# A change to a kernel

A Trainium2 kernel in raw Bass. Each change is traced through the code before it is run; then its result is given, and at the end why.

## The inputs

From the reference program:

~~~python
D_MODEL = 1024
BATCH = 1
SEQ = 512
DEPTH = 2
HEAD_DIM = 64
N_HEADS = 16
DIL_WINDOWS = (128, 512, 2048)
DIL_RATES = (1, 4, 16)
N_DIL = 3
N_KV_HEADS = 2
CMP_STRIDE = 16
CMP_LEN = 32
CMP_HIDDEN = 128
SEL_BLOCK = 64
N_SELECT = 16
SLIDE_WINDOW = 512
D_FF = 2816
Q_BLOCK = 128
ROPE_THETA = 10000.0
EPS = 1e-6
DEPTH_2 = 1
D_MIX = D_MODEL
D_LRU = D_MIX // 2
D_CONV = D_MIX - D_LRU
LRU_HEADS = 8
LRU_HEAD_DIM = D_LRU // LRU_HEADS
LRU_CONV_WIDTH = 4
LRU_C = 8.0
LRU_A_MIN = 0.9
LRU_A_MAX = 0.999
CONV_GROUPS = 8
CONV_GROUP_DIM = D_CONV // CONV_GROUPS
CONF_KERNEL = 31
PEER_HEADS = 8
PEER_N_KEYS = 128
PEER_N_EXPERTS = PEER_N_KEYS ** 2
PEER_D_QUERY = 256
PEER_HALF = PEER_D_QUERY // 2
PEER_TOPK = 16
PEER_BLOCK = 128
_drawn_inputs = setup_inputs
def setup_inputs(seed=0):
    out = dict(first_inputs(seed))
    for name, value in second_inputs(seed + 1).items():
        if name != "x":
            out[name + "_2"] = value
    return out
def setup_inputs(seed=0):
    import zlib
    import numpy as np
    out = dict(_drawn_inputs(seed))
    spreads = {}
    factors = {'a_q_gain': 6.881,
     'a_k_gain': 7.149,
     'kv_norm_g': 4.644,
     'kv_k_gain': 8.0,
     'b_q_gain': 8.0,
     'lru_b_rg_2': 36.591,
     'lru_b_ig_2': 7.661,
     'conf_norm_g_2': 13.964,
     'conf_norm_b_2': 15.289,
     'beta_lru_2': 17.473,
     'beta_conv_2': 18.682,
     'ffn_norm_g_2': 15.642,
     'final_norm_g_2': 8.694,
     'mix_norm_g_2': 2.744}
    for name, (base, spread) in spreads.items():
        noise = np.random.default_rng([zlib.crc32(name.encode()), seed]).standard_normal(out[name].shape)
        drawn = base * np.exp(spread * noise) if base else spread * noise
        out[name] = __import__('jax').numpy.asarray(drawn.astype(out[name].dtype))
    for name, factor in factors.items():
        out[name] = (out[name] * factor).astype(out[name].dtype)
    return out
~~~

## The kernel

This version passes the check below. Parts that the changes do not touch are left out, as marked.

~~~python
import concourse.bass as bass
import numpy as np
from concourse import mybir
from contextlib import ExitStack
F32 = mybir.dt.float32
F32R = mybir.dt.float32r
BF16 = mybir.dt.bfloat16
U32 = mybir.dt.uint32
ALU = mybir.AluOpType
ACT = mybir.ActivationFunctionType
AX = mybir.AxisListType
P = 128
T = 512
D = 1024
KT = D // P
# ... lines 16 to 21 left out
SLAB = 2048
NB = T // P
SLABS = dict(ffn00=33, qkv=36, awo=4, ffn01=33, wkv=3, ffn10=33, wq=4, bwo=4, ffn11=33,
             win=8, wout=4, peer=136)
FIRST, _n = {}, 0
for _k, _v in SLABS.items():
# ... lines 28 to 34 stand in the diff
    COL[_k] = _n
    _n += _v
N_COLS = _n
class Kit:
    pass
def scratch(k, ctx, name, shape, dt=F32):
    k.made += 1
    return ctx.enter_context(k.nc.sbuf_tensor(f"{name}_{k.made}", shape, dt))
def signals(k, ctx, prefix, names):
    made = {n: ctx.enter_context(k.nc.semaphore(prefix + n)) for n in names}
    ctx.callback(lambda: [k.nc.gpsimd.sem_clear(sem) for sem in made.values()])
    return made
def two_step(eng, count, body, start=0):
    pairs = count // 2
    if pairs > 1:
        with eng.Fori(0, pairs) as i:
# ... lines 51 to 63 left out
def split_hi(k, i, c):
    if isinstance(i, int) and i * 2 + c >= N_SLABS:
        return
    k.nc.scalar.wait_ge(k.raw_in[c % 2], 16 * (i + c // 2 + 1))
    k.nc.scalar.wait_ge(k.slab_used, 2 * i + c + 1)
    k.nc.scalar.activation(k.whi[:, c % 2, :], k.raw[:, c % 2, :], ACT.Copy).then_inc(k.hi_in, 1)
def split_lo(k, i, c):
    if isinstance(i, int) and i * 2 + c >= N_SLABS:
        return
    nc = k.nc
    nc.vector.wait_ge(k.hi_in, 2 * i + c + 1)
    nc.vector.tensor_tensor(k.wlo[:, c % 2, :], k.raw[:, c % 2, :], k.whi[:, c % 2, :].bitcast(F32),
                            ALU.subtract).then_inc(k.raw_free, 1)
def slab_ready(k, i, c):
    k.nc.tensor.wait_ge(k.raw_free, 2 * i + c + 3)
def mm3(k, out, slot, col, rhs_hi, rhs_lo, start, stop, m=P):
    mm = k.nc.tensor.matmul
    hi, lo = k.whi[:, slot, col:col + m], k.wlo[:, slot, col:col + m]
# ... lines 82 to 84 left out
def mm3_moving(k, out, x_hi, x_lo, slot, col, n, start, stop):
    mm = k.nc.tensor.matmul
    hi, lo = k.whi[:, slot, col:col + n], k.wlo[:, slot, col:col + n]
    mm(out, x_hi, hi, start=start, stop=False)
    mm(out, x_hi, lo, start=False, stop=False)
    return mm(out, x_lo, hi, start=False, stop=stop)
# ... lines 91 to 137 stand in the diff
        ve.wait_ge(self.s["read"], groups)
        for g in range(self.base, self.base + groups):
            m = k.mod[:, 8 * g:8 * g + 8]
            if g in (9, 10):
                if g == 10:
                    ins = ve.scalar_tensor_tensor(k.gain[:, 48:56], m, 1.0, col(k, "kv_g", 0, 8), ALU.add, ALU.mult)
# ... lines 144 to 146 left out
            at = 24 * l + 8 * sub
            if kind == 1:
                ins = ve.scalar_tensor_tensor(k.gain[:, at:at + 8], m, 1.0, col(k, "norm_g", at, 8), ALU.add, ALU.mult)
            if kind == 2:
                ins = ve.tensor_scalar(k.gate[:, at:at + 8], m, 1.0, 1.0 if sub == 1 else 0.5, ALU.add, ALU.mult)
        ins.then_inc(self.s["cols"], 1)
# ... lines 153 to 205 stand in the diff
SUM_BANK = 7
def norm_square(k, act, n, t, ring):
    act.wait_ge(k.n["h"], KT * k.norms + n + 1)
    if n > 1:
        act.wait_ge(k.n["summed"], KT * k.norms + n - 1)
    k.nc.scalar.activation(ring[:, n % 2, :], k.h[:, t, :], ACT.Square).then_inc(k.n["sq"], 1)
def norm_sum(k, pe, n, ring):
    pe.wait_ge(k.n["sq"], KT * k.norms + n + 1)
    for b in range(NB):
        last = k.nc.tensor.matmul(bank(k, SUM_BANK, 1, b), ring[:, n % 2, b * P:(b + 1) * P], k.ones[:, 0:1],
                                  start=n == 0 and b == 0, stop=n == KT - 1 and b == NB - 1)
    last.then_inc(k.n["summed"], 1)
def norm_warm(k, act):
    k.nc.scalar.activation(k.r4[:, 2, 0:1], k.ident[:, 0:1], ACT.Sqrt)
# ... lines 220 to 222 left out
def norm_rinv(k, ve):
    V = k.nc.vector
    ve.wait_ge(k.n["summed"], KT * k.norms + KT)
    V.tensor_scalar(k.r4[:, 0, :], bank(k, SUM_BANK, NB), 1.0 / D, EPS, ALU.mult, ALU.add).then_inc(k.n["mean"], 1)
    ve.wait_ge(k.n["std"], k.norms + 1)
    V.reciprocal(k.r4[:, 1, :], k.r4[:, 0, :]).then_inc(k.n["r4"], 1)
# ... lines 229 to 231 left out
        last = k.nc.tensor.matmul(bank(k, rb, P, b * P), k.r4[:, 1, b:b + 1].to_broadcast([P, P]), k.ident[:],
                                  start=True, stop=True)
    last.then_inc(k.n["r"], 1)
def norm_high(k, act, stage, shift, between=None):
    for t in range(KT):
        act.wait_ge(k.n["scaled"], KT * k.heads + t + 1)
        k.nc.scalar.activation(k.xh[:, t, :], stage[:, t % 2, :], ACT.Identity,
                               bias=0.0 if shift is None else shift[:, t:t + 1]).then_inc(k.n["hi"], 1)
        if t == 2 and between:
            between()
def norm_low(k, ve, stage, gain, shift, rb, permuted=False, between=None):
# ... lines 243 to 264 left out
def stage_ffn(k, name, norm, gate, d=None, ada_base=None):
# ... lines 266 to 270 left out
    with ExitStack() as ctx:
# ... lines 272 to 274 left out
        ada = None
        if ada_base is not None:
            ada = Ada(k, ctx, ada_base)
        silu_ready, prod_ready, hid_hi, hid_lo, y_ready = signals(
            k, ctx, "ffn_", ("silu", "prod", "hid_hi", "hid_lo", "y")).values()
        blk = ctx.enter_context(nc.Block(no_gpsimd_drain=True))
        def up_steps(eng, body):
            with eng.Fori(0, 3) as i:
                for c in range(6):
                    body(3 * i, c, i)
            for c in range(18, n_in):
                body(0, c, None)
        @blk.sync
        def _(sp):
            two_step(sp, n_in + n_out, lambda i, c: load_slab(k, sp, i, c), f + 2)
# ... lines 290 to 296 stand in the diff
                act.wait_ge(k.slab_used, 2 * i + f + c + 3)
                act.wait_ge(hid_lo, 2 * i + c + 1)
                nc.scalar.activation(sil[:, c % 2, :], bank(k, c % 2), ACT.Silu).then_inc(silu_ready, 1)
                act.wait_ge(prod_ready, 2 * i + c + 3)
                nc.scalar.activation(hh[:, bass.ds(2 * i + c, 1), :], sil[:, c % 2:c % 2 + 1, :],
# ... lines 302 to 307 stand in the diff
            for n, m in enumerate(LAST):
                norm_square(k, act, n, m, sil)
            norm_std(k, act)
        @blk.vector
        def _(ve):
            ve.sem_inc(prod_ready, 2)
            ve.sem_inc(hid_lo, 2)
            if ada:
                ada.credit(ve)
            def up(i, c, it):
                making = ada is not None and it is not None
                if making:
                    for m in MINIS[c % 3]:
                        ada.add(it, KT * (c // 3) + m)
                ve.wait_ge(silu_ready, 2 * i + c + 1)
                nc.vector.tensor_tensor(sil[:, c % 2, :], sil[:, c % 2, :], bank(k, 2 + c % 2),
                                        ALU.mult).then_inc(prod_ready, 1)
                ve.wait_ge(hid_hi, 2 * i + c + 1)
                nc.vector.tensor_tensor(hl[:, bass.ds(2 * i + c, 1), :], sil[:, c % 2:c % 2 + 1, :],
                                        hh[:, bass.ds(2 * i + c, 1), :].bitcast(F32), ALU.subtract).then_inc(hid_lo, 1)
                if making and c % 3 == 2:
# ... lines 329 to 334 stand in the diff
            two_step(ve, n_out - 1, lambda i, c: split_lo(k, i, c), f + n_in + 2)
            if ada:
                ve.wait_ge(ada.s["cols"], 1)
            for n, m in enumerate(LAST):
                if n < KT - 1:
                    ve.wait_ge(y_ready, n + 1)
# ... lines 341 to 344 left out
            norm_rinv(k, ve)
        @blk.tensor
        def _(pe):
            def up(i, c, it, first=False):
                slab_ready(k, i, f + c)
                pe.wait_ge(prod_ready, 2 * i + c + 1)
                for kt, half in ([(kt, half) for kt in range(KT) for half in range(2)] if first else
                                 [(kt, half) for half in range(2) for kt in range(KT)]):
                        if first:
                            norm_tile(k, pe, kt)
# ... lines 355 to 364 stand in the diff
            with pe.Fori(0, 2) as i:
                for c in range(6):
                    up(3 * i + 3, c, i + 1)
            for c in range(18, n_in):
                up(0, c, None)
            def down(i, c, first=False, last_one=False):
                slab_ready(k, i, f + n_in + c)
# ... lines 372 to 379 stand in the diff
                        t = bass.ds(4 * i + 2 * c + r, 1)
                        last = mm3(k, bank(k, m), (f + n_in + c) % 2, r * D + m * P,
                                   hh[:, t, :].rearrange("p a t -> p (a t)"), hl[:, t, :].rearrange("p a t -> p (a t)"),
                                   first and r == 0, last_one and r == 1)
                    if last_one:
# ... lines 385 to 392 left out
            down(0, 0, first=True)
# ... lines 394 to 397 left out
def bank(k, b, n=T, at=0):
    return k.ps[:, b * T + at:b * T + at + n]
# ... lines 400 to 407 left out
def stage_project_dilated(k, d, hf, norm, qkT, vt, mask):
    nc = k.nc
    f = FIRST["qkv"] + 18 * hf
    with ExitStack() as ctx:
        def sb(name, shape, dt=F32):
            return scratch(k, ctx, name, shape, dt)
# ... lines 414 to 420 left out
        blk = ctx.enter_context(nc.Block(no_gpsimd_drain=True))
        def wait_proj(eng, g, c, r):
            if r < NB - 1:
                eng.wait_ge(s["proj"], 9 * g + 3 * c + r + 1)
            else:
                eng.wait_ge(k.slab_used, 6 * g + f + 2 * c + 1 + 3)
        @blk.sync
        def _(sp):
            sp.dma_start(rope[:], d["rope_perm"]).then_inc(s["const"], 16)
            sp.dma_start(gains[:], d["gains"][:, 0:6, :]).then_inc(s["const"], 16)
# ... lines 431 to 437 left out
        def _(pe):
            pe.sem_inc(s["tr"], 4)
# ... lines 440 to 474 left out
        def _(act):
            act.sem_inc(s["trc"], 4)
# ... lines 477 to 494 left out
        def _(ve):
            V = nc.vector
            ve.sem_inc(s["freed"], 4)
            if hf == 0:
                norm_low(k, ve, rot, norm[0], norm[1], SUM_BANK, permuted=True)
            ve.wait_ge(s["const"], 32)
# ... lines 501 to 536 left out
def stage_attend_dilated(k, d, hf, qkT, vt, mask):
    nc = k.nc
    with ExitStack() as ctx:
        def sb(name, shape, dt=F32):
            return scratch(k, ctx, name, shape, dt)
# ... lines 542 to 548 left out
        blk = ctx.enter_context(nc.Block(no_gpsimd_drain=True))
# ... lines 550 to 555 left out
        def _(gp):
            nc.gpsimd.memset(qs[HD:P, 0], 0.0).then_inc(s["zero"], 1)
            nc.gpsimd.memset(qs[0:HD, 1], 0.0).then_inc(s["zero"], 1)
            gp.sem_inc(s["staged"], 2)
            with gp.Fori(1, 4) as hp:
                for h2 in range(2):
                    gp.wait_ge(s["scores"], 8 * hp + 4 * (h2 + 1))
# ... lines 563 to 565 left out
        def _(pe):
            pe.sem_inc(s["scores"], 8)
            pe.sem_inc(s["tr"], 4)
            pe.sem_inc(s["pv"], 2)
# ... lines 570 to 572 left out
            with pe.Fori(0, 4) as hp:
                def scores(v):
# ... lines 575 to 577 left out
                    for g in range(3):
# ... lines 579 to 581 left out
                        at, n = (0, T) if g == 0 else (T + (g - 1) * P, P)
# ... lines 583 to 593 left out
                def values(v):
                    h2, rq = divmod(v, NB)
                    pe.wait_ge(s["ptc"], 16 * hp + 2 * v + 4)
                    pe.wait_ge(s["o"], 8 * hp + v + 3)
                    for j in range(6):
                        g, r = (0, j) if j < 4 else (j - 3, rq)
                        last = nc.tensor.matmul(bank(k, 6 + v % 2, HD), pt[:, v % 2, j * P:(j + 1) * P],
                                                vt[:, g, r, bass.ds(hp * P + h2 * HD, HD)], start=j == 0, stop=j == 5)
                    last.then_inc(s["pv"], 1)
# ... lines 603 to 611 left out
        def _(act):
            act.sem_inc(s["ptc"], 2)
            rows, src = queries(1, 0)
            nc.scalar.activation(qs[rows, 1, :, :], src, ACT.Copy).then_inc(s["first1"], 1)
            with act.Fori(0, 4) as hp:
                def exps(v):
                    act.wait_ge(s["masked"], 8 * hp + v + 3)
                    act.wait_ge(s["o"], 8 * hp + v + 1)
                    nc.scalar.activation(sm[:, v % 2, :], sm[:, v % 2, :], ACT.Exp, scale=HD ** -0.5,
                                         bias=st[:, v % 4, 2:3], accum_out=st[:, v % 4, 3:4]).then_inc(s["exp"], 1)
# ... lines 622 to 633 left out
        def _(ve):
            V = nc.vector
            ve.sem_inc(s["masked"], 2)
            ve.sem_inc(s["o"], 4)
            rows, src = queries(0, 0)
            V.tensor_copy(qs[rows, 0, :, :], src).then_inc(s["first0"], 1)
            with ve.Fori(0, 4) as hp:
                def masked(v):
# ... lines 642 to 644 left out
                    ve.sem_inc(s["turn"], 1)
# ... lines 646 to 668 left out
def stage_out_projection(k, name, gate, permuted=False, attention=True):
    nc = k.nc
    f = FIRST[name]
    with ExitStack() as ctx:
        ring = scratch(k, ctx, "norm_ring", [P, 2, T])
        out = lambda m: bank(k, (m + SUM_BANK) % KT)
        s = signals(k, ctx, "op_", ("tr", "hi", "lo", "h_back", "y"))
        blk = ctx.enter_context(nc.Block(no_gpsimd_drain=True))
# ... lines 677 to 750 left out
def stage_shared_kv(k, d, mod):
    nc = k.nc
    f = FIRST["wkv"]
    NC = 31
    with ExitStack() as ctx:
        def sb(name, shape, dt=F32):
            return scratch(k, ctx, name, shape, dt)
# ... lines 758 to 769 left out
        blk = ctx.enter_context(nc.Block(no_gpsimd_drain=True))
# ... lines 771 to 774 left out
        def _(sp):
            for dst, src in ((w1[:], d["phi_w1"]), (w2[:], d["phi_w2"]), (pos[:], d["cmp_pos"]),
                             (rope[:], d["rope_nat"]), (gains[:], d["gains"][:, 7:10, :])):
                sp.dma_start(dst, src).then_inc(s["const"], 16)
# ... lines 779 to 790 left out
        def _(pe):
# ... lines 792 to 799 left out
            for c in (1, 2):
# ... lines 801 to 809 left out
                if c == 1:
                    pe.wait_ge(s["const"], 80)
# ... lines 812 to 838 left out
        def _(act):
# ... lines 840 to 844 left out
            for c in (1, 2):
# ... lines 846 to 850 left out
                if c == 1:
                    act.wait_ge(s["ph1"], 1)
                    for i in range(2):
                        nc.scalar.activation(hid[:, 2 * i:2 * i + 2, :].rearrange("p h c -> p (h c)"),
                                             bank(k, 6, 2 * NC, i * 64), ACT.Silu).then_inc(s["hid"], 1)
# ... lines 856 to 869 left out
        def _(ve):
            V = nc.vector
            norm_low(k, ve, ct, mod[0], mod[1], SUM_BANK, between=lambda: split_lo(k, 0, f + 1))
            ve.wait_ge(s["const"], 80)
# ... lines 874 to 923 left out
def stage_project_nsa(k, d, norm, qT, gates, kT, vn, kcT, vc):
    nc = k.nc
    f = FIRST["wq"]
    with ExitStack() as ctx:
        def sb(name, shape, dt=F32):
            return scratch(k, ctx, name, shape, dt)
# ... lines 930 to 936 left out
        blk = ctx.enter_context(nc.Block(no_gpsimd_drain=True))
        @blk.sync
        def _(sp):
            for dst, src in ((rope[:], d["rope_nat"]), (gains[:], d["gains"][:, 6:7, :]), (wg[:], d["w_gate"])):
                sp.dma_start(dst, src).then_inc(s["const"], 16)
# ... lines 942 to 990 left out
        def _(act):
# ... lines 992 to 998 left out
            act.wait_ge(s["const"], 48)
# ... lines 1000 to 1047 left out
def stage_attend_nsa(k, d, qT, gates, kT, vn, kcT, vc):
    nc = k.nc
    NC, U = 31, 4 * NB * 3
    with ExitStack() as ctx:
        def sb(name, shape, dt=F32):
            return scratch(k, ctx, name, shape, dt)
# ... lines 1054 to 1064 left out
        blk = ctx.enter_context(nc.Block(no_gpsimd_drain=True))
# ... lines 1066 to 1072 left out
        def _(sp):
            sp.dma_start(causal[:], d["mask_causal"]).then_inc(s["const"], 16)
            sp.dma_start(mcmp[:], d["mask_cmp"]).then_inc(s["const"], 16)
        @blk.gpsimd
        def _(gp):
            with gp.Fori(0, 4) as jp:
                for hd in range(4):
                    gp.wait_ge(s["scores"], U * jp + 12 * (hd + 1))
# ... lines 1081 to 1089 left out
        def _(pe):
# ... lines 1091 to 1094 left out
            with pe.Fori(0, 4) as jp:
                def scores(u):
# ... lines 1097 to 1101 left out
                    at, w_ = (kv * 32, 32) if br == 0 else ((2 * (br - 1) + kv) * T, n)
# ... lines 1103 to 1114 left out
                def values(u):
                    hd, b, br, n = unit(u)
                    kv = hd // 2
                    pe.wait_ge(s["ptc"], U * jp + u + 4)
                    if br == 0:
                        pe.wait_ge(s["o"], 16 * jp + u // 3 + 1)
                    out = bank(k, 6 + (u // 3) % 2, HD, br * HD)
                    for j, (at, w_) in enumerate(blocks(n)):
                        rhs = vc[:, kv, :] if br == 0 else vn[:, br - 1, j, kv * HD:(kv + 1) * HD]
                        last = nc.tensor.matmul(out, pt[0:w_, u % 3, at:at + P], rhs, start=j == 0, stop=at + w_ == n)
                    last.then_inc(s["pv"], 1)
# ... lines 1126 to 1135 left out
        def _(act):
# ... lines 1137 to 1143 left out
            with act.Fori(0, 4) as jp:
                def exps(u):
# ... lines 1146 to 1149 left out
                    nc.scalar.activation(sm[:, u % 3, 0:n], sm[:, u % 3, 0:n], ACT.Exp, scale=HD ** -0.5,
                                         bias=mx[:, u % 3, 1:2],
                                         accum_out=den[:, (u // 3) % 2, u % 3:u % 3 + 1]).then_inc(s["exp"], 1)
                def copies(u):
                    n = unit(u)[3]
                    rows, cols = (NC, P) if n == NC else (P, n)
# ... lines 1156 to 1273 left out
            act.sem_inc(s["read"], 2)
# ... lines 1275 to 1304 left out
def stage_mixer(k, d, norm):
    nc = k.nc
    with ExitStack() as ctx:
        z = scratch(k, ctx, "mx_z", [P, 16, T])
        y = scratch(k, ctx, "mx_y", [P, 8, T])
        with ExitStack() as conv:
            glu = scratch(k, conv, "cv_glu", [P, 4, T + 2 * MARGIN])
            acc = scratch(k, conv, "cv_acc", [P, 4, T])
# ... lines 1313 to 1383 left out
def stage_lru_branch(k, d, z, y):
    nc = k.nc
    with ExitStack() as ctx:
# ... lines 1387 to 1412 left out
        def _(act):
# ... lines 1414 to 1416 left out
            for dr in range(2):
                if dr == 1:
                    act.wait_ge(s["h"], 1)
                for j in range(2):
                    for t in range(4):
                        act.wait_ge(s["mm"], 8 * dr + 4 * j + t + 1)
                        nc.scalar.activation((r if j == 0 else i_)[:, t, :], bank(k, 4 * j + t), ACT.Sigmoid,
                                             bias=col(k, "b_rg" if j == 0 else "b_ig", 4 * dr + t)).then_inc(s["gate"], 1)
# ... lines 1425 to 1433 left out
        def _(ve):
# ... lines 1435 to 1440 left out
                V.tensor_scalar(xc[:, t, :], xp[:, t, 0:T], col(k, "lconv_w", t), col(k, "lconv_b", t),
                                ALU.mult, ALU.add).then_inc(s["tap"], 1)
# ... lines 1443 to 1445 left out
                    V.scalar_tensor_tensor(xc[:, t, :], xp[:, t, tap:tap + T], col(k, "lconv_w", 4 * tap + t),
                                           xc[:, t, :], ALU.mult, ALU.add).then_inc(s["tap"], 1)
            n = [0]
            def step(ins):
                n[0] += 1
                ins.then_inc(s["lam"], 1)
                ve.wait_ge(s["lam"], n[0])
            ve.wait_ge(s["ex"], 2)
            e, q, q2, acc, m = (ls[:, j, :] for j in (1, 2, 3, 4, 5))
# ... lines 1455 to 1463 left out
            step(V.tensor_scalar(m, col(k, "lam", 0, 8), 0.0, 8.0, ALU.min, ALU.mult))
# ... lines 1465 to 1495 left out
def stage_two_norms(k, d, y):
# ... lines 1497 to 1499 left out
    with ExitStack() as ctx:
# ... lines 1501 to 1504 left out
        blk = ctx.enter_context(nc.Block(no_gpsimd_drain=True))
# ... lines 1506 to 1519 left out
        def _(pe):
            pe.wait_ge(s["sum"], len(ADDS))
# ... lines 1522 to 1531 left out
        def _(ve):
            V = nc.vector
            for n, (first, t) in enumerate(ADDS):
# ... lines 1535 to 1539 left out
                if n < 2:
                    V.scalar_tensor_tensor(sums[:, half, :], sq[:, first, :], EPS * T / P, sq[:, t, :], ALU.add, ALU.add)\
                        .then_inc(s["sum"], 1)
                else:
                    ve.wait_ge(s["sum"], n - 1)
                    V.tensor_tensor(sums[:, half, :], sums[:, half, :], sq[:, t, :], ALU.add).then_inc(s["sum"], 1)
# ... lines 1546 to 1564 left out
AT_V = 8 + N_U
PLAIN = (14, 15, 16)
SPREAD_AT = 17
TAIL_AT = SPREAD_AT + 32
def peer_order(pq, u):
    made = [pq[0]]
# ... lines 1571 to 1573 left out
def stage_peer(k, d, norm, out):
# ... lines 1575 to 1577 left out
    with ExitStack() as ctx:
        def into(stack):
            return lambda name, shape, dt=F32: scratch(k, stack, name, shape, dt)
        sb = into(ctx)
# ... lines 1582 to 1617 left out
        blk = ctx.enter_context(nc.Block(no_gpsimd_drain=True))
# ... lines 1619 to 1629 left out
        def _(sp):
            sp.dma_start(keys[:], d["keys"]).then_inc(s["const"], 16)
            sp.dma_start(iota[:], d["iota"]).then_inc(s["const"], 16)
            sp.dma_start(gain[:], d["fin_g"]).then_inc(s["const"], 16)
# ... lines 1634 to 1640 left out
        def _(gp):
            def store_act(h, j):
                gp.wait_ge(s["ug"], 4 * h + 2 * j + 2 + 4)
                gp.dma_start(k.act_dram[bass.ds(2 * h + j, 1), :, :].rearrange("a p n -> (a p) n"),
                             ge[:, j % 2].rearrange("p c t -> p (c t)")).then_inc(s["act_out"], 16)
                gp.wait_ge(s["act_out"], 32 * h + 16 * j + 16)
                gp.sem_inc(s["act_free"], 1)
            def store_gates(i, c):
                gp.wait_ge(s["g"], 16 * i + 8 * c + 8 + 4)
                gp.dma_start(k.g_dram[bass.ds(2 * i + c, 1), :, :].rearrange("a p n -> (a p) n"),
                             g[:, c].rearrange("p i t -> p (i t)")).then_inc(s["g_out"], 16)
                gp.wait_ge(s["g_out"], 32 * i + 16 * c + 16)
                gp.sem_inc(s["g_free"], 1)
            def load_act(h, j):
                if not (isinstance(h, int) and 2 * h + j < 2):
                    gp.wait_ge(s["prod"], 4 * h + 2 * j - 2)
                gp.dma_start(ai[:, j % 2].rearrange("p c t -> p (c t)"),
                             k.act_dram[bass.ds(2 * h + j, 1), :, :].rearrange("a p n -> (a p) n")).then_inc(a_in[j % 2], 16)
            def load_gates(i, c):
                if not (isinstance(i, int) and 2 * i + c < 2):
                    gp.wait_ge(s["prod"], 8 * i + 4 * c - 4)
# ... lines 1662 to 1664 left out
            gp.sem_inc(s["act_free"], 2)
            gp.sem_inc(s["g_free"], 2)
# ... lines 1667 to 1689 left out
        def query(pe, i, c, n):
            slab_ready(k, i, n)
            first = isinstance(i, int)
# ... lines 1693 to 1727 left out
        def values(pe, h, j, first=False, final=False):
            pe.wait_ge(s["lo"], 4 * h + 2 * j + 2)
            slab_ready(k, h, f + AT_V + j)
            slot = (f + AT_V + j) % 2
            for r in ((2, 3, 0, 1) if first else range(NB)):
                if first and r == 0:
                    pe.wait_ge(s["ug"], 2 * N_U + 4)
                tok = slice(r * P, (r + 1) * P)
                for dh in range(2):
                    for half in range(2):
                        at = half * D + dh * T
                        hi, lo = gh[:, j % 2, half, tok], gl[:, j % 2, half, tok]
                        for n, (x, w) in enumerate(((hi, k.whi), (hi, k.wlo), (lo, k.whi))):
                            last = nc.tensor.matmul(bank(k, 2 * r + dh), x, w[:, slot, at:at + T],
                                                    start=first and half == 0 and n == 0,
                                                    stop=final and half == 1 and n == 2)
                if final:
                    last.then_inc(s["y"], 1)
            if not final:
                last.then_inc(k.slab_used, 1)
        @blk.tensor
        def _(pe):
            pe.sem_inc(s["ug"], 4)
            pe.sem_inc(s["mm"], 4)
            norm_spread(k, pe, 5)
            query(pe, 0, 0, f)
            pe.wait_ge(s["const"], 48)
# ... lines 1755 to 1790 left out
        def _(act):
# ... lines 1792 to 1812 left out
            def distance(i, q):
                act.wait_ge(s["act_a"], 16 * i + q + 1)
                A(dist[:], iota[:], ACT.Abs, bias=minus_i[:, bass.ds(64 * i + 4 * q + 3, 1)]).then_inc(s["dist"], 1)
            def own_token(i, q):
                at = bass.ds(64 * i + 4 * q + 3, 1)
                act.wait_ge(s["mm"], 16 * i + q + 1)
                act.wait_ge(s["dist"], 16 * i + q + 1)
                A(a[:, q % 4, 3, :], dist[:], ACT.Relu, scale=minus_g[:, at], bias=st[:, 2, at]).then_inc(s["act_a"], 1)
# ... lines 1821 to 1834 left out
            act.sem_inc(s["g"], 4)
# ... lines 1836 to 1858 left out
            act.sem_inc(s["act_a"], 1)
# ... lines 1860 to 1862 left out
            def step(i, n, last=False):
                at = 2 * i, SPREAD_AT + n, 2 * i, f + 8 + SPREAD_AT + n
# ... lines 1865 to 1896 left out
            for r in range(NB):
                act.wait_ge(s["sum"], r + 1)
                A(sq[:], h_tok[:, r, :], ACT.Square, accum_out=fin[:, 0, r:r + 1]).then_inc(s["sq"], 1)
# ... lines 1900 to 1902 left out
        def _(ve):
            V = nc.vector
            made = [0]
            def link(i, c, ins):
                made[0] += 1
                ins.then_inc(s["ch"], 1)
                ve.wait_ge(s["ch"], STEPS * (2 * i + c + 2) + made[0])
            tiles = [(r, h) for r in range(NB) for h in range(2)]
            def best_of_each(i, c):
# ... lines 1912 to 1914 left out
                for r, h in tiles:
                    ins = V.max(v[:, r, h, 0:8], sc[:, c % 2, h, r, :])
                link(i, c, ins)
                V.tensor_copy(den[:, 0, 1:2], iota[:, 0:1])
                for r, h in tiles:
                    V.max_index(ix[:, r, h, 0:8], v[:, r, h, 0:8], sc[:, c % 2, h, r, :])
                    ins = V.match_replace(sc2[:, h, r, :], v[:, r, h, 0:8], sc[:, c % 2, h, r, :], -3e38)
                link(i, c, ins)
                V.tensor_copy(den[:, 0, 2:3], iota[:, 0:1])
                for r, h in tiles:
                    ins = V.max(v[:, r, h, 8:16], sc2[:, h, r, :])
                link(i, c, ins)
                V.tensor_copy(den[:, 0, 3:4], iota[:, 0:1])
                for r, h in tiles:
                    ins = V.max_index(ix[:, r, h, 8:16], v[:, r, h, 8:16], sc2[:, h, r, :])
                link(i, c, ins)
            def best_of_pairs(i, c):
# ... lines 1932 to 1937 left out
                for r in range(NB):
                    ins = V.max(top[:, r, 0:8], flat(cand, r))
                link(i, c, ins)
                V.tensor_copy(den[:, 1, 1:2], iota[:, 0:1])
                for r in range(NB):
                    V.max_index(pos[:, r, 0:8], top[:, r, 0:8], flat(cand, r))
                    ins = V.match_replace(flat(cand2, r), top[:, r, 0:8], flat(cand, r), -3e38)
                link(i, c, ins)
                V.tensor_copy(den[:, 1, 2:3], iota[:, 0:1])
                for r in range(NB):
                    ins = V.max(top[:, r, 8:16], flat(cand2, r))
                link(i, c, ins)
                V.tensor_copy(den[:, 1, 3:4], iota[:, 0:1])
                for r in range(NB):
                    ins = V.max_index(pos[:, r, 8:16], top[:, r, 8:16], flat(cand2, r))
# ... lines 1953 to 1973 left out
            def one_hots(i, q, at_i):
                if at_i is not None:
                    ve.wait_ge(s["mm"], at_i)
                for t in range(3):
                    at = bass.ds(64 * i + 4 * q + t, 1)
# ... lines 1979 to 1996 left out
            ve.sem_inc(s["ch"], 2 * STEPS)
            norm_low(k, ve, ge[:, 0], norm[0], norm[1], 5, between=lambda: split_lo(k, 0, f + 1))
            ve.wait_ge(s["const"], 48)
# ... lines 2000 to 2015 left out
            ve.sem_inc(s["chained"], 1)
# ... lines 2017 to 2043 left out
            def add(r):
                ve.wait_ge(s["y"], r + 1)
                V.tensor_tensor(h_tok[:, r, :], h_tok[:, r, :], k.ps[:, 2 * r * T:2 * (r + 1) * T], ALU.add).then_inc(s["sum"], 1)
            def finish(r):
                ve.wait_ge(s["sq"], r + 1)
                V.tensor_scalar(fin[:, 1, r:r + 1], fin[:, 0, r:r + 1], 1.0 / D, EPS, ALU.mult, ALU.add).then_inc(s["mean"], 1)
# ... lines 2050 to 2091 left out
def more_layouts(np, a):
# ... lines 2093 to 2095 left out
    out.update(
# ... lines 2097 to 2099 left out
        w_gate=np.asarray(a["b_w_qg"][0][:, 1024:], f).reshape(KT, P, 48).transpose(1, 0, 2),
        phi_w1=np.asarray(a["phi_w1"], f).reshape(2, 16, 2, HD, P).transpose(2, 3, 0, 1, 4).reshape(P, 2, 16, P),
        phi_w2=np.asarray(a["phi_w2"], f).transpose(1, 0, 2),
        fin_g=np.broadcast_to(np.asarray(a["final_norm_g_2"], f)[None], (P, D)),
        cmp_pos=np.tile(np.asarray(a["cmp_pos"], f).transpose(2, 0, 1), (2, 1, 1)),
# ... lines 2105 to 2107 left out
def build(nc, d, out):
    k = Kit()
    k.nc = nc
    k.made = 0
    with ExitStack() as ctx:
        def sb(name, shape, dt=F32):
            return ctx.enter_context(nc.sbuf_tensor(name, shape, dt))
        k.cols = sb("cols", [P, N_COLS])
# ... lines 2116 to 2126 stand in the diff
        k.raw = sb("raw", [P, 2, SLAB])
        k.whi = sb("w_hi", [P, 2, SLAB], F32R)
        k.wlo = sb("w_lo", [P, 2, SLAB], F32R)
        k.ps = ctx.enter_context(nc.psum_tensor("ps", [P, 8 * T], F32))
        k.raw_in = [ctx.enter_context(nc.semaphore(f"raw_in{s}")) for s in range(2)]
        k.mini_in = [ctx.enter_context(nc.semaphore(f"mini_in{s}")) for s in range(ADA_RING)]
        k.hi_in = ctx.enter_context(nc.semaphore("hi_in"))
        k.raw_free = ctx.enter_context(nc.semaphore("raw_free"))
        k.slab_used = ctx.enter_context(nc.semaphore("slab_used"))
        k.norms = k.heads = 0
        k.n = {n: ctx.enter_context(nc.semaphore("norm_" + n)) for n in
               ("h", "sq", "summed", "mean", "std", "r4", "r", "scaled", "hi", "lo")}
        k.w_dram = d["slabs"]
        k.h_dram = nc.dram_tensor("h_dram", [P, KT * T], F32).ap()
        k.kv_dram = {n: nc.dram_tensor(f"{n}_dram", shape, F32).ap() for n, shape in (
# ... lines 2142 to 2144 left out
        def ga(l, s):
            return k.gain[:, 24 * l + 8 * s:24 * l + 8 * s + 8], k.mod[:, shift_of(l, s):shift_of(l, s) + 8]
# ... lines 2147 to 2162 left out
def layouts(np, x, c, norm_g, w_ada, b_ada, ffn_w_in, ffn_w_out, a_w_qkv, a_q_gain, a_k_gain, a_w_o, kv_norm_g,
# ... lines 2164 to 2168 left out
    def tiles(v):
        return np.asarray(v, f).reshape(-1, P).T
# ... lines 2171 to 2176 left out
    slabs = np.zeros((N_SLABS, P, SLAB), f)
    def put(name, a, at=0):
        slabs[FIRST[name] + at:FIRST[name] + at + len(a)] = a
    for l in range(2):
        for s in range(2):
            w = np.asarray(ffn_w_in[l, s], f).reshape(KT, P, 2, FT, P).transpose(3, 1, 0, 2, 4)
            put(f"ffn{l}{s}", w.reshape(FT, P, SLAB))
            w = np.asarray(ffn_w_out[l, s], f).reshape(FT // 2, 2, P, D).transpose(0, 2, 1, 3)
            put(f"ffn{l}{s}", w.reshape(FT // 2, P, SLAB), FT)
    w = np.asarray(a_w_qkv[0], f).reshape(2, 4, P, 3, 3, 2, 512).transpose(5, 3, 4, 0, 2, 1, 6)
    put("qkv", w.reshape(36, P, SLAB))
    put("awo", lhs_slabs(a_w_o[0]))
    put("wkv", lhs_slabs(w_kv))
    put("wq", rhs_slabs(np.asarray(b_w_qg[0])[:, :1024]))
    put("bwo", lhs_slabs(b_w_o[0]))
    put("win", lhs_slabs(np.asarray(w_in_2[0])[:, MIX_ORDER]))
    put("wout", lhs_slabs(w_out_2[0]))
    u = np.asarray(peer_u_2[0], f).reshape(64, 2, P, KT, P).transpose(0, 4, 3, 1, 2).reshape(64, P, SLAB)
# ... lines 2195 to 2203 stand in the diff
                lam=tiles(lru_lambda_2), cconv_w=tiles(conf_conv_w_2), cconv_b=tiles(conf_conv_b_2),
                cn_g=tiles(conf_norm_g_2), cn_b=tiles(conf_norm_b_2), beta_l=tiles(beta_lru_2),
                beta_c=tiles(beta_conv_2), ffn_g=tiles(ffn_norm_g_2))
# ... lines 2207 to 2213 stand in the diff
def kernel(**inputs):
    import numpy as np
    import concourse.bacc as bacc
    from concourse.bass_utils import run_bass_kernel_spmd
    arrays = layouts(np, **{n: np.asarray(v) for n, v in inputs.items()})
    nc = bacc.Bacc("TRN2", target_bir_lowering=False, num_devices=1)
    d = {n: nc.dram_tensor("in_" + n, a.shape, F32, kind="ExternalInput").ap() for n, a in arrays.items()}
    out = nc.dram_tensor("out", [T, D], F32, kind="ExternalOutput").ap()
    build(nc, d, out)
    r = run_bass_kernel_spmd(nc, [{"in_" + n: a for n, a in arrays.items()}], core_ids=[0])
    return r.results[0]["out"].reshape(1, T, D)
~~~

## The check

Each version is built for the chip and then run in the instruction-level simulator with its race detector on. The run must end, and the outputs must be finite and agree with the reference within bounds. A version can fail by a data race, a semaphore race, a deadlock, NaN or inf, wrong values, a read of memory that it has not written, or a refusal by the build. The simulator fills memory that was never written with NaN and refuses most reads of bytes that still belong to an earlier tile. The race detector takes semaphore waits and drains, with what follows from them, as order. Queue order serves between TensorE's matmuls and transposes, except in the row-tile case below; on another engine it does not order a compute instruction's write after an earlier compute instruction's read, whatever the distance. It also counts as data races, when nothing orders them, two engines on one PSUM bank and 32-partition quadrant, reads included; two matmuls from different row tiles of one tiling mode into one bank and quadrant; and two Pool instructions in which different Q7 cores both read or both write the same 16 partitions, the cores being counted from each operand's start partition. A wait on an engine's compute instruction covers its earlier compute instructions. Most reads of SBUF or PSUM bytes last written under another tensor's name are refused, padding included.

## Change 1, to the kernel above

~~~diff
--- before.py
+++ after.py
@@ -28,7 +28,7 @@
     FIRST[_k] = _n
     _n += _v
 N_SLABS = _n
-COLS = dict(c=8, norm_g=48, b_ada=160, kv_g=8, mix_g=8, lconv_w=16, lconv_b=4, b_rg=8, b_ig=8, lam=8,
+COLS = dict(norm_g=48, b_ada=160, kv_g=8, mix_g=8, lconv_w=16, lconv_b=4, b_rg=8, b_ig=8, lam=8,
             cconv_w=124, cconv_b=4, cn_g=4, cn_b=4, beta_l=4, beta_c=4, ffn_g=8)
 COL, _n = {}, 0
 for _k, _v in COLS.items():
@@ -91,47 +91,40 @@
 def col(k, name, j=0, n=1):
     return k.cols[:, COL[name] + j:COL[name] + j + n]
 ADA_RING = 4
-ADA_COLS = 8
 class Ada:
-    def __init__(self, k, ctx, base):
-        ring = scratch(k, ctx, "ada_ring", [P, ADA_RING, 8 * P])
-        self.slots = [ring[:, j, :] for j in range(ADA_RING)]
-        self.k, self.base, self.acc, self.psum = k, base, bank(k, 5, 8 * P), bank(k, 4)
-        self.s = signals(k, ctx, "ada_", ("used", "summed", "read", "cols"))
-        self.loaded = max(0, self.base - 2) * 2 + (4 if base else 0)
-    def load(self, eng, d, pairs):
-        with eng.Fori(0, pairs) as i:
-            for m in range(2 * KT):
-                eng.wait_ge(self.s["used"], 16 * i + m + 1)
-                if m % KT == 3:
-                    eng.wait_ge(self.s["summed"], 2 * i + m // KT + 1)
-                eng.dma_start(self.slots[m % ADA_RING], d["w_ada"][bass.ds(16 * i + m + 8 * self.base, 1), :, :]
-                              .rearrange("a p n -> (a p) n")).then_inc(self.k.mini_in[m % ADA_RING], 16)
+    def __init__(self, k, ctx, base, ring=ADA_RING):
+        self.ring, self.k, self.base = ring, k, base
+        made = scratch(k, ctx, "ada_ring", [P, ring, D])
+        self.slots = [made[:, j, :] for j in range(ring)]
+        self.c = bank(k, 5, D)
+        self.s = signals(k, ctx, "ada_", ("c_in", "c", "used", "read", "cols"))
+        self.slot_in = k.mini_in if base else list(signals(k, ctx, "ada_", [f"in{j}" for j in range(ring)]).values())
+        self.loaded = max(0, base - 2) * 2
+    def load_c(self, eng, d):
+        eng.dma_start(self.slots[-1], d["c_rows"]).then_inc(self.s["c_in"], 16)
+    def silu_c(self, act):
+        act.wait_ge(self.s["c_in"], 16)
+        self.k.nc.scalar.activation(self.c, self.slots[-1], ACT.Silu).then_inc(self.s["c"], 1)
+    def load(self, eng, d, i, m):
+        eng.wait_ge(self.s["used"], 16 * i + m + 1)
+        if m == self.ring - 1:
+            eng.wait_ge(self.s["c"], 1)
+        eng.dma_start(self.slots[m % self.ring], d["w_ada"][bass.ds(16 * i + m + 8 * self.base, 1), :, :]
+                      .rearrange("a p n -> (a p) n")).then_inc(self.slot_in[m % self.ring], 16)
     def credit(self, ve):
-        ve.sem_inc(self.s["used"], ADA_RING)
+        ve.sem_inc(self.s["used"], self.ring)
     def add(self, i, m):
         k, ve = self.k, self.k.nc.vector
-        ve.wait_ge(k.mini_in[m % ADA_RING], 16 * (4 * i + self.loaded + m // ADA_RING + 1))
-        c = k.cact[:, m % KT:m % KT + 1]
-        slot = self.slots[m % ADA_RING]
-        ve.wait_ge(self.s["used"], 16 * i + m + ADA_RING)
-        if m % KT == 0:
-            ins = ve.tensor_scalar(self.acc, slot, c, None, ALU.mult)
-        else:
-            ins = ve.scalar_tensor_tensor(slot if m % KT == KT - 1 else self.acc, slot, c, self.acc, ALU.mult, ALU.add)
-        ins.then_inc(self.s["used"], 1)
-    def sum(self, i, half):
-        k, pe = self.k, self.k.nc.tensor
-        pe.wait_ge(self.s["used"], 16 * i + 8 * half + 8 + ADA_RING)
-        for j in range(ADA_COLS):
-            last = pe.matmul(self.psum[:, j:j + 1], self.slots[(KT - 1) % ADA_RING][:, j * P:(j + 1) * P], k.ones[:, 0:1], start=True, stop=True)
-        last.then_inc(self.s["summed"], 1)
+        ve.wait_ge(self.slot_in[m % self.ring], 16 * (4 * i + self.loaded + m // self.ring + 1))
+        slot = self.slots[m % self.ring]
+        ve.scalar_tensor_tensor(slot, slot, 1.0, self.c, ALU.mult, ALU.mult,
+                                accum_out=k.mod[:, bass.ds(16 * i + m + 8 * self.base, 1)]).then_inc(self.s["used"], 1)
     def columns(self, i, half):
         k, ve = self.k, self.k.nc.vector
-        ve.wait_ge(self.s["summed"], 2 * i + half + 2)
-        at = bass.ds(16 * i + 8 * (half + self.base), ADA_COLS)
-        ve.tensor_tensor(k.mod[:, at], self.psum[:, 0:ADA_COLS],
-                         k.cols[:, bass.ds(16 * i + 8 * (half + self.base) + COL["b_ada"], ADA_COLS)], ALU.add)\
+        ve.wait_ge(self.s["used"], 16 * i + 8 * half + 8 + self.ring)
+        at = bass.ds(16 * i + 8 * (half + self.base), KT)
+        ve.tensor_tensor(k.mod[:, at], k.mod[:, at],
+                         k.cols[:, bass.ds(16 * i + 8 * (half + self.base) + COL["b_ada"], KT)], ALU.add)\
             .then_inc(self.s["read"], 1)
     def gains(self, groups):
         k, ve = self.k, self.k.nc.vector
@@ -153,53 +146,54 @@
 def stage_init(k, d):
     nc = k.nc
     with ExitStack() as ctx:
-        par_in, c_ready, const, ones = signals(k, ctx, "init_", ("par_in", "c_ready", "const", "ones")).values()
-        ada = Ada(k, ctx, 0)
+        par_in, const, ones = signals(k, ctx, "init_", ("par_in", "const", "ones")).values()
+        ada = Ada(k, ctx, 0, 2 * KT)
         ring = scratch(k, ctx, "norm_ring", [P, 2, T])
         blk = ctx.enter_context(nc.Block(no_gpsimd_drain=True))
         @blk.sync
         def _(sp):
+            sp.dma_start(k.h[:], d["x"]).then_inc(const, 16)
             sp.dma_start(k.cols[:], d["cols"]).then_inc(par_in, 16)
+            sp.dma_start(k.ident[:], d["ident"]).then_inc(const, 16)
             load_slab(k, sp, 0, 0)
             load_slab(k, sp, 0, 1)
-            sp.dma_start(k.ident[:], d["ident"]).then_inc(const, 16)
-            sp.dma_start(k.h[:], d["x"]).then_inc(const, 16)
             sp.wait_ge(const, 32)
             sp.sem_inc(k.n["h"], KT)
         @blk.gpsimd
         def _(gp):
-            ada.load(gp, d, 1)
+            ada.load_c(gp, d)
+            for m in range(2 * KT):
+                ada.load(gp, d, 0, m)
         @blk.scalar
         def _(act):
-            act.wait_ge(par_in, 16)
-            nc.scalar.activation(k.cact[:], col(k, "c", 0, 8), ACT.Silu).then_inc(c_ready, 1)
-            split_hi(k, 0, 0)
+            ada.silu_c(act)
             for t in range(KT):
                 norm_square(k, act, t, t, ring)
             norm_warm(k, act)
             norm_std(k, act)
+            split_hi(k, 0, 0)
         @blk.tensor
         def _(pe):
             pe.sem_inc(k.slab_used, 2)
-            pe.sem_inc(ada.s["summed"], 1)
-            ada.sum(0, 0)
             pe.wait_ge(ones, 1)
             for t in range(KT):
                 norm_sum(k, pe, t, ring)
-            ada.sum(0, 1)
         @blk.vector
         def _(ve):
             ve.sem_inc(k.raw_free, 2)
             ada.credit(ve)
             nc.vector.memset(k.ones[:], 1.0).then_inc(ones, 1)
-            ve.wait_ge(c_ready, 1)
+            ve.wait_ge(ada.s["c"], 1)
             for m in range(2 * KT):
                 ada.add(0, m)
-                if m % KT == KT - 1:
-                    ada.columns(0, m // KT)
+                if m == KT:
+                    ve.wait_ge(par_in, 16)
+                    ada.columns(0, 0)
+                if m == 13:
+                    norm_rinv(k, ve)
+                    split_lo(k, 0, 0)
+            ada.columns(0, 1)
             ada.gains(2)
-            split_lo(k, 0, 0)
-            norm_rinv(k, ve)
     k.norms += 1
 def shift_of(l, s):
     return 88 * l + 24 * s
@@ -290,7 +284,10 @@
         if ada:
             @blk.gpsimd
             def _(gp):
-                ada.load(gp, d, 3)
+                ada.load_c(gp, d)
+                with gp.Fori(0, 3) as i:
+                    for m in range(2 * KT):
+                        ada.load(gp, d, i, m)
         @blk.scalar
         def _(act):
             def up(i, c, it):
@@ -302,6 +299,8 @@
                                      ACT.Copy).then_inc(hid_hi, 1)
                 split_hi(k, i, f + c + 2)
             norm_high(k, act, sil, norm[1], lambda: split_hi(k, 0, f + 1))
+            if ada:
+                ada.silu_c(act)
             up_steps(act, up)
             two_step(act, n_out - 1, lambda i, c: split_hi(k, i, c), f + n_in + 2)
             norm_warm(k, act)
@@ -329,6 +328,8 @@
                     ada.columns(it, c // 3)
                 split_lo(k, i, f + c + 2)
             norm_low(k, ve, sil, norm[0], norm[1], SUM_BANK, between=lambda: split_lo(k, 0, f + 1))
+            if ada:
+                ve.wait_ge(ada.s["c"], 1)
             up_steps(ve, up)
             if ada:
                 ada.gains(6)
@@ -355,10 +356,6 @@
                         last = mm3(k, bank(k, 2 * half + c % 2), (f + c) % 2, kt * 256 + half * P, k.xh[:, kt, :],
                                    k.xl[:, kt, :], kt == 0, kt == KT - 1)
                 last.then_inc(k.slab_used, 1)
-                if ada and it is not None and c % 3 == 2:
-                    ada.sum(it, c // 3)
-            if ada:
-                pe.sem_inc(ada.s["summed"], 1)
             norm_spread(k, pe, SUM_BANK)
             for c in range(6):
                 up(0, c, 0, c == 0)
@@ -372,8 +369,8 @@
                 for n, m in enumerate((4, 5, 6, 7, 0, 1, 2, 3) if first else LAST if last_one else range(KT)):
                     if first and m == 4:
                         pe.wait_ge(hid_lo, 4)
-                        if ada:
-                            pe.wait_ge(ada.s["read"], 6)
+                    if first and m == 5 and ada:
+                        pe.wait_ge(ada.s["read"], 6)
                     if first and m == 0:
                         pe.wait_ge(hid_lo, FT + 2)
                     for r in range(2):
@@ -2116,11 +2113,10 @@
         k.mod = sb("mod", [P, COLS["b_ada"]])
         k.gain = sb("gain", [P, 56])
         k.gate = sb("gate", [P, 48])
-        k.cact = sb("silu_c", [P, 8])
         k.ident = sb("ident", [P, P])
         k.ones = sb("ones", [P, 8])
         k.r4 = sb("norm_r4", [P, 3, NB])
-        sb("align", [P, 8])
+        sb("align", [P, 24])
         k.h = sb("h", [P, KT, T])
         k.xh = sb("x_hi", [P, KT, T], F32R)
         k.xl = sb("x_lo", [P, KT, T], F32R)
@@ -2195,9 +2191,9 @@
     v = np.asarray(peer_v_2[0], f).reshape(64, 2, P, D).transpose(0, 2, 1, 3).reshape(64, P, SLAB)
     put("peer", peer_order(lhs_slabs(peer_w_q_2[0]), u))
     put("peer", v, 72)
-    ada = [np.asarray(w, f).reshape(KT, P, -1, 8 * P).transpose(2, 0, 1, 3).reshape(-1, P, 8 * P)
+    ada = [np.asarray(w, f).T.reshape(-1, P, D)
            for w in (w_ada[0], w_ada_kv, w_ada[1])]
-    cols = dict(c=tiles(c), norm_g=tiles(norm_g), b_ada=np.concatenate(
+    cols = dict(norm_g=tiles(norm_g), b_ada=np.concatenate(
                     [tiles(b_ada[0]), tiles(b_ada_kv), tiles(b_ada[1])], 1),
                 kv_g=tiles(kv_norm_g), mix_g=tiles(mix_norm_g_2), lconv_w=tiles(lru_conv_w_2),
                 lconv_b=tiles(lru_conv_b_2), b_rg=tiles(lru_b_rg_2), b_ig=tiles(lru_b_ig_2),
@@ -2207,7 +2203,7 @@
     a = dict(
         x=np.asarray(x, f)[0].T.reshape(KT, P, T).transpose(1, 0, 2),
         cols=np.concatenate([cols[n] for n in COLS], 1),
-        ident=np.eye(P, dtype=f), w_ada=np.concatenate(ada, 0), slabs=slabs,
+        ident=np.eye(P, dtype=f), c_rows=np.broadcast_to(np.asarray(c, f), (P, D)), w_ada=np.concatenate(ada, 0), slabs=slabs,
     )
     a.update(more_layouts(np, locals()))
     return {n: np.ascontiguousarray(v, f) for n, v in a.items()}
~~~

### Trace

Step 1, the hunks in order.
- COLS drops `c=8`; every later COL offset and N_COLS fall by 8.
- Ada: ring size becomes a parameter; PSUM bank 4 and `summed` go; `c` is banks 5 and 6; new semaphores `c_in`, `c`, and per-slot ones for base 0; each add becomes a row product with `accum_out` into k.mod; `columns` adds the bias in place.
- stage_init: ring of 16, DMA order changed, the c_rows load, Silu into PSUM, norm_rinv and split_lo moved to m == 13, PE sums removed.
- stage_ffn: load_c and a Fori on gpsimd, silu_c after norm_high, a VectorE wait on `c`, PE sums and credit removed, the `read` wait moved from m == 4 to m == 5.
- build: cact removed, align widened to 24. layouts: w_ada transposed, c_rows added.

Step 2, layout and values. Is `np.asarray(w, f).T.reshape(-1, P, D)` matched to k.mod? Row block j, partition p holds all 1024 input weights of output 128j+p. `add` writes column 16i+m+8·base = j. The bias `tiles(b_ada[0])` is `reshape(-1, P).T`, so [p, j] is output 128j+p. They agree. The block counts follow b_ada's widths, 160 in all, and the concatenation order is unchanged. c_rows broadcasts c (batch 1) to [P, D], the same vector on every partition. Product and free-axis sum give silu(c)·w. This needs the accumulator of `scalar_tensor_tensor` to add; the Trainium skill does not say which operation that output applies here. Sum is the ordinary reading, and this is a residual risk.

Step 3, addresses. Removed: 8 columns of cols and 8 of cact, 16 in all. `align` grows from 8 to 24, so h, xh and xl keep their places. COL is computed from COLS, and the host concatenates `for n in COLS`, so the dropped key is consistent. The only printed reader of "c" was the deleted activation, and the only printed reader of k.cact was the deleted line in the old `add`.

Step 4, init space. The ring is 16·4096 = 65536 bytes. h, xh, xl, raw, whi and wlo take 16 KiB each, 96 KiB; norm ring 4 KiB; the small tensors about 4 KiB. The sum is near 168 KiB against about 208 KiB. Semaphores here: about 19 lasting, 3+5+16 local, below the 256 on the core, of which some are reserved. The names in0..in15 differ from `c_in` and `c` under the one prefix.

Step 5, init slots. Credit 16 makes `used` 16. Loads m = 0..15 wait for m+1 ≤ 16, so all pass after the credit. Slot 15 holds c_rows first: does load 15 overwrite it early? `if m == self.ring - 1: eng.wait_ge(self.s["c"], 1)` puts it after the Silu has finished reading, and the Silu waited for c_in 16. Add m waits on its own slot semaphore for 16·(0+0+0+1) = 16, one DMA each. No two DMAs in flight share one.

Step 6, init VectorE. Adds 0..8 follow the wait on `c`. At m == 8, par_in 16 is awaited, then columns(0,0) waits for 0+0+8+16 = 24, meaning adds 0..7 have completed; it updates mod 0:8 while add 8 writes mod 8. Disjoint. Add 15 brings `used` to 32; columns(0,1) waits for 16·0+8+8+16 = 32. gains(2) waits `read` 2 and reads cols after par_in. The in-place bias add has identical input and output patterns.

Step 7, init progress. At m == 13 VectorE waits `summed` = 8. PE needs `ones`, given before the adds, and `sq`. ScalarE needs `h`, which SP raises after const 32, covering x and ident. ScalarE's silu_c needs only the gpsimd DMA. norm_std waits for `mean`, given by norm_rinv, and split_hi comes afterwards, then split_lo waits hi_in 1. Slab DMAs are independent. Load 15 needs `c`, already given. No cycle. norm_warm reads ident after norm_square waited on `h`, and SP's const wait precedes that increment.

Step 8, operands and banks. The Silu writes 1024 fp32 over banks 5 and 6: 4-byte, legal for ScalarE. The add has SBUF in0, PSUM in1 and an immediate, so one PSUM tensor input, and no pair of SBUF inputs in different quadrants. Bank 7 alone serves norm_sum and norm_rinv, so no engine meets 5 or 6 while the Silu writes; VectorE reads only after `c`.

Step 9, ffn counts. With base 2, 8, 14, each stage runs 48 loads, 12 per mini_in slot. `loaded` = (base−2)·2 = 0, 12, 24. Init no longer uses mini_in, so dropping the 4 is exact. For base 8, i = 0, m = 0: wait 16·13, the thirteenth load. For i = 2, m = 15: 16·(8+12+3+1) = 16·24, the last. Load i, m waits for 16i+m+1: with credit 4 this means add 16i+m−4, the former user of that slot, is done. Load 3 also waits on `c`, so c_rows in slot 3 is safe. columns(2,1) waits 32+8+8+4 = 52 = 4+48.

Step 10, removed per-add wait. It guarded a chain through acc. Now each add reads its own slot and c and writes its own mod column; slot reuse is guarded by `used` and the DMA semaphore. No chain remains. MINIS is not printed; the old `columns` at `c % 3 == 2` already needed all eight adds, and the new wait asks for the same.

Step 11, ffn PSUM. Does ScalarE's write to 5 and 6 meet PE? norm_spread uses bank 7 and up uses 0..3. Down visits 4, 5, ...: bank 4 has lost its other user, and before 5 comes `pe.wait_ge(ada.s["read"], 6)`, covering the six columns and all adds ahead of them. Order 4,5,6,7 puts 6 behind that wait as well. VectorE's adds follow `ve.wait_ge(ada.s["c"], 1)`.

Step 12, ffn progress and entry. load_c has no wait, so it starts at block entry, as the Pool memsets in stage_attend_dilated and the SP loads elsewhere do; the claim rests on the block boundary ordering the prior stage's accesses. silu_c comes after norm_high, which needs norm_low and, for its split_hi, the slab load and `slab_used`; norm_low needs nothing from `c`. PE's `read` wait needs VectorE's first eighteen ups, whose inputs precede down. Every PE `summed` increment has gone together with the waits on it in `columns` and `load`, so none is orphaned. `c_in` and all weight DMAs are consumed before the clears.

Step 13, weighing. No certain or possible race was found. The riskiest new access is the reuse of the last slot for c_rows, closed by the load's wait on `c`; next is down's bank 5, closed by the moved `read` wait. What remains is the accumulator's operation and a register-held accum column. The forecast is a pass.

Verdict before the run: it passes the check (chance of passing: 85 in 100).

### Result

The version deadlocked.

~~~text
DeadlockException: Deadlock detected!
simulate(): machine quiescent with 5 timeline(s) still parked — deadlock:
  The program has branches, so an instruction said to be still to come may never run.
  Core 0: PL is stuck at I-7101 (DMACopy, kernel.py:112): it waits for descriptor-ring space: Sem122 is 0 and must be >= 16.
  Core 0: ACT is stuck at I-23445 (FusedRegOps, just before kernel.py:298): ffn_prod (Sem216) is 19 and must be >= 20. DVE I-7443 (TensorTensor, kernel.py:322) adds 1 on each pass of its loop, and DVE is stuck in that loop at I-23475; 9 more instructions would add to it.
  Core 0: PE is stuck at I-8464 (EventSemaphore, just before kernel.py:82): raw_free (Sem107) is 94 and must be >= 95. DVE I-7457 (TensorTensor, kernel.py:75) adds 1 on each pass of its loop, and DVE is stuck in that loop at I-23475; 91 more instructions would add to it.
  Core 0: DVE is stuck at I-23475 (FusedRegOps, just before kernel.py:120): mini_in2 (Sem104) is 368 and must be >= 384. PL I-6980 (DMACopy, kernel.py:112) adds 16 on each pass of its loop, and PL is stuck in that loop at I-7101; 7 more instructions would add to it.
  Core 0: SP is stuck at I-23418 (FusedRegOps, just before kernel.py:62): raw_free (Sem107) is 94 and must be >= 95. DVE I-7457 (TensorTensor, kernel.py:75) adds 1 on each pass of its loop, and DVE is stuck in that loop at I-23475; 91 more instructions would add to it.
~~~

## Trying a fix

PL waits for descriptor-ring space, through Sem122 >= 16. Counting from mini_in2 = Sem104 and raw_free = Sem107, Sem122 is likely the first stage's `ada_c_in`, cleared to 0 by the callback in `signals`. mini_in2 must be >= 384 at base 8: i = 2, m = 14. Pool has then reached its DMA 17 + 49 + 1 + 47 = 114. At 9 descriptors per engine that makes 1026, likely past a 1024-entry ring, so it needs DMA 1's entries and their completion count. Change 1 moved init's Pool completions from lasting `mini_in` to local `in0`..`in15` and put the new c_rows loads on local `c_in`; the later `c_in` clears and the sixteen slots repeat the slip. Step 12 saw only waits inside a stage. A repair must keep all these completion counts alive across stages; lasting semaphores do that and keep the loads on Pool and one semaphore per slot.

~~~diff
--- before.py
+++ after.py
@@ -98,11 +98,13 @@
         self.slots = [made[:, j, :] for j in range(ring)]
         self.c = bank(k, 5, D)
-        self.s = signals(k, ctx, "ada_", ("c_in", "c", "used", "read", "cols"))
-        self.slot_in = k.mini_in if base else list(signals(k, ctx, "ada_", [f"in{j}" for j in range(ring)]).values())
+        self.s = signals(k, ctx, "ada_", ("c", "used", "read", "cols"))
+        self.slot_in = k.mini_in if base else k.first_in
+        k.row_loads += 1
+        self.row_count = 16 * k.row_loads
         self.loaded = max(0, base - 2) * 2
     def load_c(self, eng, d):
-        eng.dma_start(self.slots[-1], d["c_rows"]).then_inc(self.s["c_in"], 16)
+        eng.dma_start(self.slots[-1], d["c_rows"]).then_inc(self.k.row_in, 16)
     def silu_c(self, act):
-        act.wait_ge(self.s["c_in"], 16)
+        act.wait_ge(self.k.row_in, self.row_count)
         self.k.nc.scalar.activation(self.c, self.slots[-1], ACT.Silu).then_inc(self.s["c"], 1)
     def load(self, eng, d, i, m):
@@ -2127,4 +2129,7 @@
         k.raw_in = [ctx.enter_context(nc.semaphore(f"raw_in{s}")) for s in range(2)]
         k.mini_in = [ctx.enter_context(nc.semaphore(f"mini_in{s}")) for s in range(ADA_RING)]
+        k.first_in = [ctx.enter_context(nc.semaphore(f"first_in{s}")) for s in range(2 * KT)]
+        k.row_in = ctx.enter_context(nc.semaphore("row_in"))
+        k.row_loads = 0
         k.hi_in = ctx.enter_context(nc.semaphore("hi_in"))
         k.raw_free = ctx.enter_context(nc.semaphore("raw_free"))
~~~

No Pool completion semaphore of `Ada` is cleared any more, so a ring wait on an old DMA finds its count reached. `row_in` rises by 16 in each of the four stages and `row_count` asks for 16, 32, 48 and 64; `first_in` serves one DMA per slot. The lasting semaphores grow by 17, which left-out stages must still have room for. A value or accumulator fault hidden by the deadlock is the larger risk. Chance of passing: 84 in 100.

The patched version passed the check.

The run confirms that lasting completion semaphores remove the deadlock; the patched version was not run on a chip. The ring size of 1024, the number 114 for the stopped DMA and the name `ada_c_in` for Sem122 stay guesses: the run measures none of them, the message prints no name for Sem122, and both counts assume that left-out lines add no Pool DMA and no semaphore that shifts them. "A repair must keep all these completion counts alive" is too strong, since `c_rows` and init's weights could be issued from another queue. The patch cures the fault, adds no wait, and gives up only 17 more lasting semaphores.

## Why change 1 failed

The deciding rule comes from the message: a Pool DMA must see an earlier Pool DMA's completion count before it reuses descriptor-ring space. That wait is added to those that the kernel writes, and it can fall several stages later.

Before the change, the `Ada` loads counted on `k.mini_in`, which outlives the stages and is not cleared between them, so such a wait found its count. Harm on a chip is unclear and not run.

The trace in hindsight. Step 12 went wrong: "`c_in` and all weight DMAs are consumed before the clears". That covers only the kernel's own waits; it assumed that no later instruction depends on a completed Pool DMA's semaphore. The same step's "load_c has no wait" holds only for the waits that the kernel writes, since a Pool DMA can also wait for ring space. Step 13 was wrong to leave only the accumulator's operation and the register-held column as open risks. Step 4 counted the semaphores against 256 but did not ask which of them must keep their counts after the stage. Steps 5 and 9 hold: the targets and the slot reuse of the loads were correct.

The printed code showed the exposure: `self.slot_in` for base 0 and `self.s["c_in"]` come from `signals`, whose `ctx.callback` runs `sem_clear` on them. The Trainium skill says that SWDGE descriptors occupy a finite SBUF carveout and that too many can hang, so ring reuse deserved a step. That the reuse waits on the old DMA's semaphore is shown by the checker's message.

To carry over. When a change puts Pool-issued DMAs, new or moved, onto stage-local semaphores that are cleared at stage end, check whether later Pool DMAs still need those counts to reclaim descriptor-ring space, beyond the kernel's own waits.
